# A change to a kernel

A Trainium2 kernel in Tile for eight cores. Each change is traced through the code before it is run; then its result is given, and at the end why.

## The inputs

From the reference program:

~~~python
D_MODEL = 1024
BATCH = 1
SEQ = 512
DEPTH = 2
N_MIXERS = 2
N_REC_LAYERS = (DEPTH + 1) // 2
N_ATT_LAYERS = DEPTH // 2
EPS = 1e-6
D_RNN = D_MODEL
RG_BLOCKS = 4
RG_BW = D_RNN // RG_BLOCKS
CONV_W = 4
RG_C = 8.0
H_ATT = 16
D_QK = 64
D_V = 64
D_LAT = 128
H_IDX = 8
D_IDX = 64
TOPK_MAX = 256
Q_BLOCK = 128
ATT_SCALE = D_QK ** -0.5
IDX_W_SCALE = (H_IDX ** -0.5) * (D_IDX ** -0.5)
ATT_IN_SPLITS = [H_ATT * D_QK,
                 H_ATT * D_QK + D_LAT,
                 H_ATT * D_QK + D_LAT + H_IDX * D_IDX,
                 H_ATT * D_QK + D_LAT + H_IDX * D_IDX + D_IDX]
ATT_IN_DIM = ATT_IN_SPLITS[-1] + H_IDX
NUM_BUCKETS = 32
MAX_DISTANCE = 128
MAX_EXACT = NUM_BUCKETS // 2
D_FF = 4 * D_MODEL
kernel_name = "hybrid_rglru_dsa_sqrelu_trunk"
_drawn_inputs = setup_float32
def setup_float32(seed: int = 0) -> dict:
    key = jax.random.key(0)
    ks = jax.random.split(key, 24)
    nr, na, L = N_REC_LAYERS, N_ATT_LAYERS, DEPTH
    f32 = jnp.float32
    def nrm(k, shape, scale):
        return jax.random.normal(k, shape, f32) * scale
    u = jax.random.uniform(ks[10], (nr, D_RNN), f32, 0.9, 0.999)
    return {
        "x": jax.random.normal(ks[0], (BATCH, SEQ, D_MODEL), f32),
        "norm_mix_g": 1.0 + nrm(ks[1], (L, D_MODEL), 0.02),
        "norm_mlp_g": 1.0 + nrm(ks[2], (L, D_MODEL), 0.02),
        "final_norm_g": 1.0 + nrm(ks[3], (D_MODEL,), 0.02),
        "rec_w_in": nrm(ks[4], (nr, D_MODEL, 2 * D_RNN), D_MODEL ** -0.5),
        "rec_conv_w": nrm(ks[5], (nr, CONV_W, D_RNN), CONV_W ** -0.5),
        "rec_conv_b": nrm(ks[6], (nr, D_RNN), 0.01),
        "rec_w_a": nrm(ks[7], (nr, RG_BLOCKS, RG_BW, RG_BW), RG_BW ** -0.5),
        "rec_b_a": nrm(ks[8], (nr, D_RNN), 0.01),
        "rec_w_x": nrm(ks[9], (nr, RG_BLOCKS, RG_BW, RG_BW), RG_BW ** -0.5),
        "rec_b_x": nrm(ks[11], (nr, D_RNN), 0.01),
        "rec_lambda": jnp.log(u) - jnp.log1p(-u),
        "rec_w_out": nrm(ks[12], (nr, D_RNN, D_MODEL), D_RNN ** -0.5),
        "att_w_in": nrm(ks[13], (na, D_MODEL, ATT_IN_DIM), D_MODEL ** -0.5),
        "att_kv_norm_g": 1.0 + nrm(ks[14], (na, D_LAT), 0.02),
        "att_w_uk": nrm(ks[15], (na, H_ATT, D_QK, D_LAT), D_LAT ** -0.5),
        "att_w_uv": nrm(ks[16], (na, H_ATT, D_LAT, D_V), D_LAT ** -0.5),
        "att_w_o": nrm(ks[17], (na, H_ATT * D_V, D_MODEL), (H_ATT * D_V) ** -0.5),
        "rel_bias": nrm(ks[18], (NUM_BUCKETS, H_ATT), 0.2),
        "mlp_w_up": nrm(ks[19], (L, D_MODEL, D_FF), D_MODEL ** -0.5),
        "mlp_w_down": nrm(ks[20], (L, D_FF, D_MODEL), D_FF ** -0.5),
    }
def setup_float32(seed=0):
    import zlib
    import numpy as np
    out = dict(_drawn_inputs(seed))
    spreads = {}
    factors = {'norm_mix_g': 3.211,
     'final_norm_g': 2.981,
     'rec_conv_b': 2.992,
     'rec_b_a': 8.0,
     'rec_b_x': 8.0,
     'att_kv_norm_g': 8.0,
     'rel_bias': 3.512}
    for name, (base, spread) in spreads.items():
        noise = np.random.default_rng([zlib.crc32(name.encode()), seed]).standard_normal(out[name].shape)
        drawn = base * np.exp(spread * noise) if base else spread * noise
        out[name] = __import__('jax').numpy.asarray(drawn.astype(out[name].dtype))
    for name, factor in factors.items():
        out[name] = (out[name] * factor).astype(out[name].dtype)
    return out
def setup_inputs():
    return {k: jnp.asarray(v).astype(jnp.bfloat16) for k, v in setup_float32(0).items()}
~~~

## The kernel

This version passes the check below. Lines that stand in the diff are not repeated here, as marked.

~~~python
import math
import numpy as np
import ml_dtypes
import concourse.bass as bass
from concourse import mybir
BF = mybir.dt.bfloat16
F32 = mybir.dt.float32
F16 = mybir.dt.float16
ACTF = mybir.ActivationFunctionType
ALU = mybir.AluOpType
AX = mybir.AxisListType
GROUPS = [list(range(8))]
# ... lines 13 to 18 stand in the diff
        "rec_w_a": (None, ("core_a", "core_b"), None, "hbm"),
        "rec_w_x": (None, ("core_a", "core_b"), None, "hbm"),
        "rec_b_a": (None, every),
        "rec_b_x": (None, every),
        "rec_lambda": (None, every),
        "mlp_w_up": (None, None, every),
        "mlp_w_down": (None, every, None),
    }
def _bucket_table():
    d = 511 - np.arange(1024)
    n = np.maximum(d, 0)
    nf = np.maximum(n, 1).astype(np.float32)
    large = 16 + (np.log(nf / np.float32(16)) / np.float32(math.log(8)) * np.float32(16)).astype(np.int32)
    b = np.where(n < 16, n, np.minimum(large, 31))
    t = np.zeros((33, 1024), np.float32)
    t[b, np.arange(1024)] = (d >= 0).astype(np.float32)
    t[32] = np.where(d >= 0, 0.0, NEG)
    return t.astype(ml_dtypes.bfloat16)
def _consts():
    c = np.zeros((128, 576), np.float32)
    i = np.arange(128)
    c[i, i] = 1.0
    c[i, 128 + i % 64] = 1.0
    c[:, 192:320] = (i[:, None] % 64 == i[None, :] % 64)
    c[:64, 320:448] = (i[:64, None] == i[None, :] % 64)
    c[i, 448 + 64 * (i // 64) + 63 - i % 64] = 1.0
    return c.astype(ml_dtypes.bfloat16)
def kernel(tc, ins, outs):
    nc = tc.nc
    out = outs[0]
    V, S, P, T = nc.vector, nc.scalar, nc.gpsimd, nc.tensor
    ctab = nc.inline_tensor(_consts(), name="ctab")
# ... lines 51 to 56 stand in the diff
        tc.add_manual_dep(a.ins, b.ins.name, SYNC, reason="order")
    def exchange(name, dst, src, **kw):
        reduce = "reduce" in kw
        with tc.collective(replica_groups=GROUPS, shared_outs=[dst], shared_ins=[src] if reduce else [],
                           sems=1, stream=name) as cc:
            (s,) = cc.sems
            if reduce:
                kw["op"] = ALU.add
            inc = cc.remote_dma_broadcast_einops(dst, src, remote_sem=s, **kw)
            cc.wait_inc(s, inc, acquire=[dst], acquire_for_writing=[src] if reduce else [])
    with tc.sbuf_pool(name="w", bufs=1) as wp, tc.sbuf_pool(name="tmp", bufs=2) as tp, \
            tc.psum_pool(name="ps", bufs=6) as pp, tc.psum_pool(name="pst", bufs=2) as pt:
        l0cm = tc.sbuf_pool(name="l0", bufs=1)
        lp = l0cm.__enter__()
        def mm_tile(name):
            return pp.tile([128, 512], F32, name=name, tag="mm")
        def tr_tile(name, dt=BF):
            return pt.tile([128, 1024], dt, name=name, tag="tr")
# ... lines 75 to 92 stand in the diff
        nc.sync.dma_start(out=rows[8:9, :], in_=ins["rec_conv_b"][:, bass.ds(pid * 128, 128)])
        nc.sync.dma_start(out=rows[9:10, :], in_=ins["rec_conv_b"][:, bass.ds(sib * 128, 128)])
        nc.sync.dma_start(out=rows[10:11, :], in_=ins["rec_b_a"][:, :])
# ... lines 96 to 103 stand in the diff
        for w, n in ((wa, "rec_w_a"), (wx, "rec_w_x")):
            nc.sync.dma_start(out=w[:, 0, :], in_=ins[n][0, 0, bass.ds(half * 128, 128), :])
            nc.sync.dma_start(out=w[:, 1, :], in_=ins[n][0, 0, bass.ds(128 - half * 128, 128), :])
        wout = lp.tile([128, 8, 1024], BF, name="wout")
        for h in range(2):
            nc.sync.dma_start(out=wout[:, 4 * h:4 * h + 4, :],
                              in_=ins["rec_w_out"][0].rearrange("(k p) f -> p k f", p=128)[:, 4 * h:4 * h + 4, :])
        xown = wp.tile([128, 512], BF, name="xown")
        for h in range(2):
            nc.sync.dma_start(out=xown[64 * h:64 * h + 64, :],
                              in_=ins["x"][0, bass.ds(pid * 64, 64), 512 * h:512 * h + 512])
        rel = wp.tile([33, 17], BF, name="rel")
        P.memset(rel[:], 0.0)
        P.memset(rel[32:33, :], 1.0)
# ... lines 118 to 151 stand in the diff
            for h in range(2):
# ... lines 153 to 230 stand in the diff
            ps = mm_tile("xc_ps")
            for k in range(4):
                for i in range(2):
                    T.matmul(ps[:], cdiag[:, 4 * c + k, :], xrp[:, c, i, k:k + 512], start=k + i == 0, stop=k + i == 4)
            S.activation(xc[:, c, 0, :], ps[:], ACTF.Identity, bias=prm[:, 8 + c:9 + c])
            V.scalar_tensor_tensor(xc[:, c, 1, :], ps[:], prm[:, 8 + c:9 + c], xc[:, c, 0, :], op0=ALU.add, op1=ALU.subtract)
            xc_ps.append(ps)
        ga = []
        for w in (wa, wx):
            ps = mm_tile("ga_ps")
            for c in range(2):
                for i in range(2):
                    T.matmul(ps[:], w[:, c, :], xc[:, c, i, :], start=c + i == 0, stop=c + i == 2)
            ga.append(ps)
        def f32t(name):
            return lp.tile([128, 512], F32, name=name)
        tr_, tt_, av, ti = f32t("tr_"), f32t("tt_"), f32t("av"), f32t("ti")
        S.activation(tr_[:], ga[0][:], ACTF.Tanh, bias=hb[:, 0:1], scale=0.5)
        S.activation(tt_[:], tr_[:], ACTF.Tanh, bias=sp4[:], scale=sp4[:])
        S.activation(av[:], tr_[:], ACTF.Exp, bias=nsp4[:], scale=nsp4[:])
        S.activation(ti[:], ga[1][:], ACTF.Tanh, bias=hb[:, 1:2], scale=0.5)
        gs, gel = f32t("gs"), f32t("gel")
        gin = f32t("gin")
        V.tensor_tensor(gin[:], g_ps[:], rrow[:], op=ALU.mult)
        P.tensor_tensor(gs[:], gin[:], gin[:], op=ALU.mult)
        P.tensor_scalar(gs[:], gs[:], 0.044715, 1.0, op0=ALU.mult, op1=ALU.add)
        P.tensor_tensor(gs[:], gs[:], gin[:], op=ALU.mult)
        S.activation(gs[:], gs[:], ACTF.Tanh, scale=0.7978845608028654)
        V.scalar_tensor_tensor(gel[:], gs[:], 1.0, gin[:], op0=ALU.add, op1=ALU.mult)
        w2, ix, hs = f32t("w2"), f32t("ix"), f32t("hs")
# ... lines 261 to 266 stand in the diff
        V.tensor_tensor_scan(hs[:], av[:], ix[:], 0.0, op0=ALU.mult, op1=ALU.add)
        V.scalar_tensor_tensor(hs[:], hs[:], 0.5, gel[:], op0=ALU.mult, op1=ALU.mult)
# ... lines 269 to 285 stand in the diff
            junk = tp.tile([128, 512], F32, name=name + "j", tag="junk")
            ss = tp.tile([128, 1], F32, name=name + "ss", tag="ss")
# ... lines 288 to 294 stand in the diff
            r = own_rstd(xs, name)
            x32 = tp.tile([128, 512], F32, name=name + "x", tag="x32")
            V.scalar_tensor_tensor(x32[:], xs[:], r[:], g[:], op0=ALU.mult, op1=ALU.mult)
            parts = []
            hi = tp.tile([128, 512], BF, name=name + "hi", tag="nhi")
            S.copy(hi[:], x32[:])
            parts.append(hi)
            if lo:
                lw = tp.tile([128, 512], BF, name=name + "lo", tag="nlo")
                V.tensor_tensor(lw[:], x32[:], hi[:], op=ALU.subtract)
                parts.append(lw)
            res = []
            for i, p in enumerate(parts):
                ps = tr_tile(name + "tp")
                for j in range(4):
                    T.transpose(ps[:, j * 128:(j + 1) * 128], p[:, j * 128:(j + 1) * 128], ident)
                o = big().tile([128, 2, 4, 64], BF, name=f"{name}T{i}")
                (S.copy if i else V.tensor_copy)(o[:].rearrange("p h j t -> p j h t"),
# ... lines 313 to 319 stand in the diff
            for i, src in enumerate(o):
                for h in range(2):
                    gat = big().tile([128, 8, 4, 64], BF, name=f"gat{l}{i}{h}", tag=f"gat{i}{h}")
                    exchange(f"ag{l}{i}{h}", gat[:].rearrange("p r j t -> p r (j t)"),
                             src[:, h].rearrange("p j t -> p (j t)"), repeat="R p f -> S p R f")
                    pieces.append((h, gat))
            np_ = len(pieces)
            hid = big().tile([128, 4, 1 + split, 4, 8, 16], BF, name=f"hid{l}", tag="hid")
            ups = [mm_tile(f"up{f}") for f in range(4)]
# ... lines 329 to 335 stand in the diff
                    up(f, n)
# ... lines 337 to 342 stand in the diff
                    return t.rearrange("p (s m a) -> p s m a", s=8, m=4)
                def hv(i):
                    return hid[:, f, i].rearrange("p m s a -> p s m a")
                if split:
                    h32 = tp.tile([128, 512], F32, name="h32", tag="h32")
                    V.tensor_tensor(h32[:], rl[:], rl[:], op=ALU.mult)
                    S.copy(hv(0), perm(h32[:]))
                    V.tensor_tensor(hv(1), perm(h32[:]), hv(0), op=ALU.subtract)
                else:
                    V.tensor_tensor(hv(0), perm(rl[:]), perm(rl[:]), op=ALU.mult)
            pd = F32 if split else BF
            red = big().tile([128, 512], pd, name=f"red{l}")
            for c in (0, 2, 1, 3):
                part = big().tile([128, 4, 256], pd, name=f"part{l}{c}", tag=f"part{c}")
                for m in range(4):
                    ps = mm_tile("dn_ps")
                    for i in range(1 + split):
                        for f in range(4):
                            T.matmul(ps[:, 0:256], hid[:, f, i, m], wdn[l][:, f, c * 256:(c + 1) * 256],
                                     start=i + f == 0, stop=i + f == 3 + split)
                    if m % 2:
                        S.copy(part[:, m, :], ps[:, 0:256])
                    else:
                        V.tensor_copy(part[:, m, :], ps[:, 0:256])
                h, cc = c // 2, c % 2
                exchange(f"rs{l}{c}", red[64 * h:64 * h + 64, 256 * cc:256 * cc + 256], part[:], reduce="R (S a) m n -> S (m a) n")
            xnew = big().tile([128, 512], F32, name=f"xm{l}")
            V.tensor_tensor(xnew[:], xs[:], red[:], op=ALU.add)
            return xnew
        x1 = wp.tile([128, 512], F32, name="x1")
        ps = proj([yT[:, 0], yT[:, 1]], wout, "mix0")
        V.tensor_tensor(x1[:], ps[:], xown[:], op=ALU.add)
# ... lines 375 to 394 stand in the diff
        P.tensor_tensor(a16[:], aTs[0], aTs[1], op=ALU.add)
        kidup = ap.tile([128, 8, 2, 64], BF, name="kidup", tag="part2")
        for b in range(2):
            P.tensor_copy(kidup[:, :, b, :], watt[:, :, 1664:1728])
        c_ps, ki_ps = mm_tile("c_ps"), mm_tile("ki_ps")
        for i in range(2):
            for k in range(8):
                T.matmul(ki_ps[:, 0:64], kidup[:, k, :, :], aTs[i][:, k, :], start=i + k == 0, stop=i + k == 8)
        for k in range(8):
            T.matmul(c_ps[:, 0:64], watt[:, k, 1024:1152], a16[:, k, :], start=k == 0, stop=k == 7)
        ki = ap.tile([128, 64], F32, name="ki")
        V.tensor_copy(ki[:], ki_ps[:, 0:64])
        kig = ap.tile([128, 8, 64], F32, name="kig")
        exchange("eki", kig[:], ki[:], repeat="R p t -> S p R t")
        csq = ap.tile([128, 64], F32, name="csq")
# ... lines 410 to 416 stand in the diff
        exchange("eck", ckg[:], ck[:], repeat="R p t -> S p R t")
        qi = ap.tile([128, 4, 64], F32, name="qi")
        qi_ps = mm_tile("qi_ps")
        for i in range(4):
            for l in range(2):
                for k in range(8):
                    T.matmul(qi_ps[:, i * 64:(i + 1) * 64], watt[:, k, 1152 + i * 128:1280 + i * 128], aTs[l][:, k, :],
                             start=l + k == 0, stop=l + k == 8)
        S.copy(qi[:].rearrange("p i t -> p (i t)"), qi_ps[:, 0:256])
        aTd = ap.tile([128, 2, 8, 2, 64], BF, name="aTd", tag="part0")
        for l in range(2):
            for b in range(2):
                P.tensor_copy(aTd[:, l, :, b, :], aTs[l])
        wi_ps = mm_tile("wi_ps")
        for l in range(2):
            for k in range(8):
                T.matmul(wi_ps[:, 0:8], aTd[:, l, k, :, :], watt[:, k, 1728:1736], start=l + k == 0, stop=l + k == 8)
        wis = ap.tile([128, 8], F32, name="wis")
        S.copy(wis[:], wi_ps[:, 0:8])
        wd = ap.tile([128, 4, 64], F32, name="wd")
        for h2 in range(2):
            for i2 in range(2):
                for b in range(2):
                    h = 4 * i2 + 2 * b + h2
                    V.tensor_scalar(wd[64 * b:64 * b + 64, 2 * h2 + i2, :], ident2[64 * b:64 * b + 64, :],
                                    wis[64 * b:64 * b + 64, h:h + 1], None, op0=ALU.mult)
        sc_ps = mm_tile("sc_ps")
        for h2 in range(2):
            for i2 in range(2):
                n = 2 * h2 + i2
                ps = mm_tile("dot_ps")
                T.matmul(ps[:], qi[64 * h2:64 * h2 + 64, 2 * i2:2 * i2 + 2, :], kig[64 * h2:64 * h2 + 64],
                         start=True, stop=True)
                rd = tp.tile([128, 512], F32, name="rd", tag="rd")
                if n % 2:
# ... lines 452 to 461 stand in the diff
            V.match_replace(sc[(r + 1) % 2][:], m8[:], sc[r % 2][:], REPL)
        mneg = ap.tile([64, 512], BF, name="mneg")
        V.tensor_scalar(mneg[:], sc[0][:], -2e38, NEG, op0=ALU.is_gt, op1=ALU.mult)
        qT = ap.tile([128, 8, 64], F16, name="qT")
        q_ps = mm_tile("q_ps")
        for i in range(8):
            for k in range(8):
                T.matmul(q_ps[:, i * 64:(i + 1) * 64], watt[:, k, i * 128:(i + 1) * 128], a16[:, k, :],
                         start=k == 0, stop=k == 7)
        S.copy(qT[:].rearrange("p i t -> p (i t)"), q_ps[:])
        kvs = ap.tile([128, 1], F32, name="kvs")
        P.tensor_scalar(kvs[:], prm[:, 13:14], 0.125, 0.0, op0=ALU.mult, op1=ALU.add)
        ql = ap.tile([128, 16, 64], F16, name="ql")
        qlv = ql[:].rearrange("p (i b) t -> p b i t", b=2)
        for b in range(2):
            ps = mm_tile("ql_ps")
            for i in range(8):
                T.matmul(ps[:, i * 64:(i + 1) * 64], wuk[64 * b:64 * b + 64, i, :], qT[64 * b:64 * b + 64, i, :],
                         start=True, stop=True)
            S.activation(qlv[:, b], ps[:].rearrange("p (i t) -> p i t", i=8), ACTF.Copy, scale=kvs[:])
        cT = ap.tile([128, 4, 128], F16, name="cT")
        ps = tr_tile("ct_ps", F16)
        for j in range(4):
            T.transpose(ps[:, j * 128:(j + 1) * 128], ckg[:, 2 * j:2 * j + 2, :], ident16[:])
        S.copy(cT[:].rearrange("p j c -> p (j c)"), ps[:, 0:512])
        pT = ap.tile([128, 4, 8, 128], F16, name="pT", tag="hid")
        for i in range(8):
            ps = mm_tile("lg_ps")
            T.matmul(ps[:], ql[:, 2 * i:2 * i + 2, :], ckg[:], start=True, stop=False)
            T.matmul(ps[:], flip, bias[:, i, :], start=False, stop=False)
            T.matmul(ps[:], dup, mneg[:], start=False, stop=True)
            nm = tp.tile([128, 1], F32, name="nm", tag="nm")
            V.tensor_reduce(nm[:], ps[:], axis=AX.X, op=ALU.max, negate=True)
            pe = tp.tile([128, 512], F16, name="pe", tag="pe")
            sm = tp.tile([128, 1], F32, name="sm", tag="sm")
            S.activation(pe[:], ps[:], ACTF.Exp, bias=nm[:], accum_out=sm[:])
            rc = tp.tile([128, 1], F32, name="rc", tag="rc")
            V.reciprocal(rc[:], sm[:])
            pn = tp.tile([128, 512], F16, name="pn", tag="pn")
            V.tensor_scalar(pn[:], pe[:], rc[:], None, op0=ALU.mult)
            tps = tr_tile("pt_ps", F16)
            for j in range(4):
                T.transpose(tps[:, j * 128:(j + 1) * 128], pn[:, j * 128:(j + 1) * 128], ident16[:])
            src = tps[:, 0:512].rearrange("p (j x) -> p j x", j=4)
            if i % 2:
                V.tensor_copy(pT[:, :, i, :], src)
            else:
                S.copy(pT[:, :, i, :], src)
        ol = ap.tile([128, 16, 64], F16, name="ol")
        for g in range(2):
            ps = mm_tile("ol_ps")
            for j in range(4):
                T.matmul(ps[:], cT[:, j, :], pT[:, j, 4 * g:4 * g + 4, :].rearrange("p i x -> p (i x)"),
                         start=j == 0, stop=j == 3)
            S.activation(ol[:, 8 * g:8 * g + 8, :].rearrange("p h t -> p (h t)"), ps[:], ACTF.Copy, scale=prm[:, 13:14])
        oT = ap.tile([128, 8, 64], F16, name="oT")
        o_ps = mm_tile("o_ps")
        for i in range(8):
            for b in range(2):
                T.matmul(o_ps[64 * b:64 * b + 64, i * 64:(i + 1) * 64], wuv[:, 2 * i + b, :], ol[:, 2 * i + b, :],
                         start=True, stop=True)
        V.tensor_copy(oT[:].rearrange("p i t -> p (i t)"), o_ps[:])
        x3 = ap.tile([128, 512], F32, name="x3")
        ps = proj([oT[:]], wo, "mix1")
        V.tensor_tensor(x3[:], ps[:], x2[:], op=ALU.add)
        x4 = mlp(x3, 1)
        r = own_rstd(x4, "f")
        fo = ap.tile([128, 512], BF, name="fo")
        V.scalar_tensor_tensor(fo[:], x4[:], r[:], gfin[:], op0=ALU.mult, op1=ALU.mult)
        fg = ap.tile([128, 8, 512], BF, name="fg", tag="big8")
        exchange("fin", fg[:], fo[:], repeat="R p f -> S p R f")
        ov = out[0].rearrange("(r t) (h f) -> h t r f", r=8, h=2)
        for h in range(2):
            nc.sync.dma_start(out=ov[h], in_=fg[64 * h:64 * h + 64])
        apcm.__exit__(None, None, None)
~~~

## The check

Each version is built for the chip and then run in the instruction-level simulator with its race detector on. The run must end, and the outputs must be finite and agree with the reference within bounds. A version can fail by a data race, a semaphore race, a deadlock, NaN or inf, wrong values, a read of memory that it has not written, or a refusal by the build. The simulator fills memory that was never written with NaN and refuses most reads of bytes that still belong to an earlier tile. Tile gives a tile its slot at its first write; tiles of one tag take their slots in the order in which the code first writes them, while other ready work may be reordered; a deadlock over slots is found when the kernel is built.

## Change 1, to the kernel above

~~~diff
--- before.py
+++ after.py
@@ -13,6 +13,7 @@
 EPS = 1e-6
 NEG = -1e30
 REPL = -3e38
+LNEXP = "natural_log_exp_and_others"
 def input_shard_spec():
     every = ("core_a", "core_b", "hbm")
     return {
@@ -51,6 +52,8 @@
     btab = nc.inline_tensor(_bucket_table(), name="btab")
     vscr = nc.dram_tensor("vscr", [17, 576], BF)
     pid = nc.sync.partition_id()
+    pid_a = nc.scalar.partition_id()
+    sib_a = (pid_a // 2) * 2 + (1 - pid_a % 2)
     sib = (pid // 2) * 2 + (1 - pid % 2)
     SYNC = mybir.DependencyInfo(mybir.DependencyClass.Sync, mybir.DependencyReason.DATA)
     def after(a, b):
@@ -75,18 +78,21 @@
         cst = wp.tile([128, 576], BF, name="cst")
         nc.sync.dma_start(out=cst[:], in_=ctab[:, :])
         ident, ident2, dup, flip = cst[:, 0:128], cst[:, 128:192], cst[0:64, 320:448], cst[:, 448:576]
-        xt = []
-        for t in range(4):
-            a = lp.tile([128, 1024], BF, name=f"xt{t}")
-            nc.sync.dma_start(out=a[:], in_=ins["x"][0, t * 128:(t + 1) * 128, :])
-            xt.append(a)
+        rows = wp.tile([64, 128], BF, name="rows")
+        V.memset(rows[:], 0.0)
+        rowm = wp.tile([16, 128], BF, name="rowm")
+        S.dma_start(out=rowm[0:8, :], in_=ins["norm_mix_g"][0].rearrange("(k p) -> k p", p=128))
+        xt = lp.tile([128, 4, 1024], BF, name="xt")
         win = lp.tile([128, 8, 384], BF, name="win")
         wi = ins["rec_w_in"][0].rearrange("(k p) f -> p k f", p=128)
-        nc.sync.dma_start(out=win[:, :, 0:128], in_=wi[:, :, bass.ds(pid * 128 + 1024, 128)])
-        nc.sync.dma_start(out=win[:, :, 128:256], in_=wi[:, :, bass.ds(sib * 128 + 1024, 128)])
-        nc.sync.dma_start(out=win[:, :, 256:384], in_=wi[:, :, bass.ds(pid * 128, 128)])
-        rows = wp.tile([64, 128], BF, name="rows")
-        P.memset(rows[:], 0.0)
+        def load_win(c, lo, k0, k1):
+            S.dma_start(out=win[:, k0:k1, c * 128:c * 128 + 128], in_=wi[:, k0:k1, bass.ds(lo, 128)])
+        for q in range(4):
+            nc.sync.dma_start(out=xt[:, :, 256 * q:256 * q + 256],
+                              in_=ins["x"][0, :, 256 * q:256 * q + 256].rearrange("(t p) f -> p t f", p=128))
+            if q % 2 == 0:
+                load_win(0, pid_a * 128 + 1024, 2 * q, 2 * q + 4)
+                load_win(1, sib_a * 128 + 1024, 2 * q, 2 * q + 4)
         cw = ins["rec_conv_w"][0]
         nc.sync.dma_start(out=rows[0:4, :], in_=cw[:, bass.ds(pid * 128, 128)])
         nc.sync.dma_start(out=rows[4:8, :], in_=cw[:, bass.ds(sib * 128, 128)])
@@ -96,8 +102,7 @@
         nc.sync.dma_start(out=rows[11:12, :], in_=ins["rec_b_x"][:, :])
         nc.sync.dma_start(out=rows[12:13, :], in_=ins["rec_lambda"][:, :])
         nc.sync.dma_start(out=rows[13:14, :], in_=ins["att_kv_norm_g"][:, :])
-        nc.sync.dma_start(out=rows[16:32, :], in_=ins["norm_mix_g"].rearrange("l (k p) -> (l k) p", p=128))
-        nc.sync.dma_start(out=rows[32:48, :], in_=ins["norm_mlp_g"].rearrange("l (k p) -> (l k) p", p=128))
+        load_win(2, pid_a * 128, 0, 8)
         wa = wp.tile([128, 2, 128], BF, name="wa")
         wx = wp.tile([128, 2, 128], BF, name="wx")
         half = pid % 2
@@ -118,34 +123,6 @@
         nc.sync.dma_start(out=rel[0:32, 0:16], in_=ins["rel_bias"][:, :])
         bwin = wp.tile([33, 576], BF, name="bwin")
         nc.sync.dma_start(out=bwin[:], in_=btab[:, bass.ds(448 - pid * 64, 576)])
-        late = []
-        wup, wdn = [], []
-        def load_mlp(l):
-            u = wp.tile([128, 8, 512], BF, name=f"wup{l}")
-            a = nc.sync.dma_start(out=u[:], in_=ins["mlp_w_up"][l].rearrange("(k p) f -> p k f", p=128))
-            d = wp.tile([128, 4, 1024], BF, name=f"wdn{l}")
-            b = nc.sync.dma_start(out=d[:], in_=ins["mlp_w_down"][l].rearrange("(k p) f -> p k f", p=128))
-            wup.append(u)
-            wdn.append(d)
-            return [a, b]
-        load_mlp(0)
-        watt = wp.tile([128, 8, 1736], BF, name="watt")
-        wai = ins["att_w_in"][0].rearrange("(k p) f -> p k f", p=128)
-        for k in range(4):
-            late.append(nc.sync.dma_start(out=watt[:, 2 * k:2 * k + 2, :], in_=wai[:, 2 * k:2 * k + 2, :]))
-        wuk = wp.tile([128, 8, 128], BF, name="wuk")
-        late.append(nc.sync.dma_start(out=wuk[:], in_=ins["att_w_uk"][0].rearrange("(i b) d c -> (b d) i c", b=2)))
-        wuv = wp.tile([128, 16, 64], BF, name="wuv")
-        late.append(nc.sync.dma_start(out=wuv[:], in_=ins["att_w_uv"][0].rearrange("h c v -> c h v")))
-        wo = wp.tile([128, 8, 1024], BF, name="wo")
-        for h in range(2):
-            late.append(nc.sync.dma_start(out=wo[:, 4 * h:4 * h + 4, :],
-                                          in_=ins["att_w_o"][0].rearrange("(k p) f -> p k f", p=128)[:, 4 * h:4 * h + 4, :]))
-        late += load_mlp(1)
-        gfin = wp.tile([128, 512], BF, name="gfin")
-        for h in range(2):
-            late.append(nc.sync.dma_start(out=gfin[64 * h:64 * h + 64, :],
-                                          in_=ins["final_norm_g"][512 * h:512 * h + 512].unsqueeze(0).to_broadcast([64, 512])))
         grow = []
         for n, l in (("norm_mlp_g", 0), ("norm_mix_g", 1), ("norm_mlp_g", 1)):
             g = wp.tile([128, 512], BF, name=f"grow{len(grow)}")
@@ -153,78 +130,122 @@
                 nc.sync.dma_start(out=g[64 * h:64 * h + 64, :],
                                   in_=ins[n][l:l + 1, 512 * h:512 * h + 512].to_broadcast([64, 512]))
             grow.append(g)
+        wup, wdn = [], []
+        def load_mlp(l):
+            u = wp.tile([128, 8, 512], BF, name=f"wup{l}")
+            d = wp.tile([128, 4, 1024], BF, name=f"wdn{l}")
+            wup.append(u)
+            wdn.append(d)
+            us = ins["mlp_w_up"][l].rearrange("(k p) f -> p k f", p=128)
+            ds = ins["mlp_w_down"][l].rearrange("(k p) f -> p k f", p=128)
+            r = [nc.sync.dma_start(out=u[:, 4 * h:4 * h + 4], in_=us[:, 4 * h:4 * h + 4]) for h in range(2)]
+            return r + [nc.sync.dma_start(out=d[:, 2 * h:2 * h + 2], in_=ds[:, 2 * h:2 * h + 2]) for h in range(2)]
+        load_mlp(0)
+        watt = wp.tile([128, 8, 1736], BF, name="watt")
+        wuk = wp.tile([128, 8, 128], BF, name="wuk")
+        wuv = wp.tile([128, 16, 64], BF, name="wuv")
+        wo = wp.tile([128, 8, 1024], BF, name="wo")
+        gfin = wp.tile([128, 512], BF, name="gfin")
+        wai = ins["att_w_in"][0].rearrange("(k p) f -> p k f", p=128)
+        def load_watt(k, *deps):
+            a = nc.sync.dma_start(out=watt[:, 2 * k:2 * k + 2, :], in_=wai[:, 2 * k:2 * k + 2, :])
+            for d in deps:
+                after(a, d)
+        def load_att(dep):
+            after(nc.sync.dma_start(out=wuk[:], in_=ins["att_w_uk"][0].rearrange("(i b) d c -> (b d) i c", b=2)), dep)
+            nc.sync.dma_start(out=wuv[:], in_=ins["att_w_uv"][0].rearrange("h c v -> c h v"))
+        def load_wo(dep):
+            for h in range(2):
+                after(nc.sync.dma_start(out=wo[:, 4 * h:4 * h + 4, :],
+                                        in_=ins["att_w_o"][0].rearrange("(k p) f -> p k f", p=128)[:, 4 * h:4 * h + 4, :]), dep)
+        def load_fin(dep):
+            for h in range(2):
+                after(nc.sync.dma_start(out=gfin[64 * h:64 * h + 64, :],
+                                        in_=ins["final_norm_g"][512 * h:512 * h + 512].unsqueeze(0).to_broadcast([64, 512])), dep)
         epsc = wp.tile([128, 1], F32, name="epsc")
         P.memset(epsc[:], EPS)
         pair = wp.tile([128, 128], F32, name="pair")
-        P.tensor_copy(pair[:], cst[:, 192:320])
+        P.tensor_scalar(pair[:], cst[:, 192:320], 1.0 / 1024, 0.0, op0=ALU.mult, op1=ALU.add)
         ones = wp.tile([128, 128], F32, name="ones")
-        P.memset(ones[:], 1.0)
+        P.memset(ones[:], 1.0 / 128)
+        ident32 = wp.tile([128, 128], F32, name="ident32")
+        P.tensor_copy(ident32[:], ident)
+        ident16 = wp.tile([128, 128], F16, name="ident16")
+        P.tensor_copy(ident16[:], ident)
+        def warm(n, w=512):
+            ps = mm_tile("warm")
+            for _ in range(n):
+                T.matmul(ps[:, 0:w], junkw[:, 0:128], junkw[:, 0:w], start=True, stop=True)
+        junkw = wp.tile([128, 512], BF, name="junkw")
+        V.memset(junkw[:], 0.0)
+        warm(10)
+        gps = tr_tile("gps")
+        T.transpose(gps[:, 0:16], rowm[:], ident[0:16, 0:16])
+        gcol = wp.tile([128, 8], F32, name="gcol")
+        V.tensor_copy(gcol[:], gps[:, 0:8])
+        def rstd_of(ss_ap, n, name):
+            ln = tp.tile([128, n], F32, name=name + "ln", tag=f"ln{n}")
+            S.activation(ln[:], ss_ap, ACTF.Ln, bias=epsc[:])
+            r = tp.tile([128, n], F32, name=name + "r", tag=f"rs{n}")
+            S.activation(r[:], ln[:], ACTF.Exp, scale=-0.5)
+            return r
+        xT = lp.tile([128, 2, 8, 512], BF, name="xT")
+        xr_ps = [mm_tile(f"xr_ps{c}") for c in range(2)]
+        g_ps = mm_tile("g_ps")
+        def in_proj(k, c, ps):
+            for i in range(2):
+                T.matmul(ps[:], win[:, k, c * 128:c * 128 + 128], xT[:, i, k, :], start=i + k == 0, stop=i + k == 8)
+        for k in range(8):
+            xps = tr_tile("xps")
+            for t in range(4):
+                T.transpose(xps[:, t * 128:(t + 1) * 128], xt[:, t, k * 128:(k + 1) * 128], ident)
+            S.activation(xT[:, 0, k, :], xps[:, 0:512], ACTF.Copy, scale=gcol[:, k:k + 1])
+            V.scalar_tensor_tensor(xT[:, 1, k, :], xps[:, 0:512], gcol[:, k:k + 1], xT[:, 0, k, :],
+                                   op0=ALU.mult, op1=ALU.subtract)
+            if k:
+                for c in range(2):
+                    in_proj(k - 1, c, xr_ps[c])
+        for c in range(2):
+            in_proj(7, c, xr_ps[c])
         prm_ps = tr_tile("prm_ps")
         T.transpose(prm_ps[:, 0:64], rows[:], ident[0:64, 0:64])
         prm = wp.tile([128, 64], F32, name="prm")
         V.tensor_copy(prm[:], prm_ps[:, 0:64])
         spl = wp.tile([128, 1], F32, name="spl")
         S.activation(spl[:], prm[:, 12:13], ACTF.Softplus, scale=-1.0)
-        sp4 = wp.tile([128, 1], F32, name="sp4")
-        V.tensor_scalar(sp4[:], spl[:], 4.0, None, op0=ALU.mult)
-        nsp4 = wp.tile([128, 1], F32, name="nsp4")
-        V.tensor_scalar(nsp4[:], spl[:], -4.0, None, op0=ALU.mult)
-        hb = wp.tile([128, 2], F32, name="hb")
-        V.tensor_scalar(hb[:], prm[:, 10:12], 0.5, None, op0=ALU.mult)
-        cdiag = lp.tile([128, 8, 128], BF, name="cdiag")
-        for i in range(8):
-            V.tensor_scalar(cdiag[:, i, :], ident, prm[:, i:i + 1], None, op0=ALU.mult)
-        ident16 = wp.tile([128, 128], F16, name="ident16")
-        P.tensor_copy(ident16[:], ident)
-        ident32 = wp.tile([128, 128], F32, name="ident32")
-        P.tensor_copy(ident32[:], ident)
-        wih = lp.tile([128, 8, 384], BF, name="wih")
-        wil = lp.tile([128, 8, 384], BF, name="wil")
-        for k in range(8):
-            V.tensor_scalar(wih[:, k, :], win[:, k, :], prm[:, 16 + k:17 + k], None, op0=ALU.mult)
-            V.scalar_tensor_tensor(wil[:, k, :], win[:, k, :], prm[:, 16 + k:17 + k], wih[:, k, :],
-                                   op0=ALU.mult, op1=ALU.subtract)
-        def rstd_of(ss_ap, n, count, name):
-            ln = tp.tile([128, n], F32, name=name + "ln", tag=f"ln{n}")
-            S.activation(ln[:], ss_ap, ACTF.Ln, bias=epsc[:], scale=1.0 / count)
-            r = tp.tile([128, n], F32, name=name + "r", tag=f"rs{n}")
-            S.activation(r[:], ln[:], ACTF.Exp, scale=-0.5)
-            return r
-        hT = lp.tile([128, 8, 512], BF, name="hT")
+        S.preload_act_table_set(LNEXP)
         ss4 = wp.tile([128, 4], F32, name="ss4")
         for t in range(4):
             junk = tp.tile([128, 1024], BF, name="junk", tag="junk")
-            S.activation(junk[:], xt[t][:], ACTF.Square, accum_out=ss4[:, t:t + 1])
-        for k in range(8):
-            xps = tr_tile("xps")
-            for t in range(4):
-                T.transpose(xps[:, t * 128:(t + 1) * 128], xt[t][:, k * 128:(k + 1) * 128], ident)
-            if k % 2:
-                V.tensor_copy(hT[:, k, :], xps[:, 0:512])
-            else:
-                S.copy(hT[:, k, :], xps[:, 0:512])
-        r4 = rstd_of(ss4[:], 4, 1024, "r4")
+            S.activation(junk[:], xt[:, t, :], ACTF.Square, accum_out=ss4[:, t:t + 1])
+        r4s = wp.tile([128, 4], F32, name="r4s")
+        V.tensor_scalar(r4s[:], ss4[:], 1.0 / 1024, None, op0=ALU.mult)
+        r4 = rstd_of(r4s[:], 4, "r4")
         rr_ps = mm_tile("rr_ps")
         for t in range(4):
             T.matmul(rr_ps[:, t * 128:(t + 1) * 128], r4[:, t:t + 1].to_broadcast([128, 128]), ident32[:],
                      start=True, stop=True)
+        S.preload_act_table_set("exp_and_others")
         rrow = lp.tile([128, 512], F32, name="rrow")
         S.copy(rrow[:], rr_ps[:])
-        def in_proj(lo, name):
-            ps = mm_tile(name)
-            for i, w in enumerate((wih, wil)):
-                for k in range(8):
-                    T.matmul(ps[:], w[:, k, lo:lo + 128], hT[:, k, :], start=i + k == 0, stop=i + k == 8)
-            return ps
+        cdiag = lp.tile([128, 8, 128], BF, name="cdiag")
+        for i in range(8):
+            V.tensor_scalar(cdiag[:, i, :], ident, prm[:, i:i + 1], None, op0=ALU.mult)
+        sp4 = wp.tile([128, 1], F32, name="sp4")
+        P.tensor_scalar(sp4[:], spl[:], 4.0, 0.0, op0=ALU.mult, op1=ALU.add)
+        nsp4 = wp.tile([128, 1], F32, name="nsp4")
+        P.tensor_scalar(nsp4[:], spl[:], -4.0, 0.0, op0=ALU.mult, op1=ALU.add)
+        hb = wp.tile([128, 2], F32, name="hb")
+        P.tensor_scalar(hb[:], prm[:, 10:12], 0.5, 0.0, op0=ALU.mult, op1=ALU.add)
         xrp = lp.tile([128, 2, 2, 516], BF, name="xrp")
         P.memset(xrp[:], 0.0)
         for c in range(2):
-            ps = in_proj(c * 128, "xr_ps")
             x32 = tp.tile([128, 512], F32, name="x32", tag="x32")
-            V.tensor_tensor(x32[:], ps[:], rrow[:], op=ALU.mult)
+            V.tensor_tensor(x32[:], xr_ps[c][:], rrow[:], op=ALU.mult)
             S.copy(xrp[:, c, 0, 3:515], x32[:])
             V.tensor_tensor(xrp[:, c, 1, 3:515], x32[:], xrp[:, c, 0, 3:515], op=ALU.subtract)
-        g_ps = in_proj(256, "g_ps")
+        for k in range(8):
+            in_proj(k, 2, g_ps)
         xc = lp.tile([128, 2, 2, 512], BF, name="xc")
         xc_ps = []
         for c in range(2):
@@ -261,6 +282,7 @@
         V.tensor_tensor(w2[:], av[:], av[:], op=ALU.mult)
         V.scalar_tensor_tensor(w2[:], w2[:], 1.0, tt_[:], op0=ALU.add, op1=ALU.mult)
         S.activation(w2[:], w2[:], ACTF.Sqrt, scale=0.25)
+        S.preload_act_table_set(LNEXP)
         P.tensor_scalar(ti[:], ti[:], 1.0, 0.0, op0=ALU.add, op1=ALU.add)
         V.scalar_tensor_tensor(ix[:], xc_ps[0][:], prm[:, 8:9], ti[:], op0=ALU.add, op1=ALU.mult)
         V.tensor_tensor(ix[:], w2[:], ix[:], op=ALU.mult)
@@ -269,17 +291,17 @@
         y = lp.tile([128, 2, 512], BF, name="y")
         S.copy(y[:, 0, :], hs[:])
         ylast = V.tensor_tensor(y[:, 1, :], hs[:], y[:, 0, :], op=ALU.subtract)
-        for l in late:
-            after(l, ylast)
+        load_watt(0)
         yT = lp.tile([128, 2, 8, 64], BF, name="yT")
         exchange("e1", yT[:], y[:], rearrange="R p a (S t) -> S p a R t")
+        last = {}
         def proj(lhs, w, name):
             ps = mm_tile(name)
             n = len(lhs)
             for h in range(2):
                 for i, l in enumerate(lhs):
                     for k in range(8):
-                        T.matmul(ps[64 * h:64 * h + 64, :], l[:, k, :], w[:, k, 512 * h:512 * h + 512],
+                        last["proj"] = T.matmul(ps[64 * h:64 * h + 64, :], l[:, k, :], w[:, k, 512 * h:512 * h + 512],
                                  start=i + k == 0, stop=i + k == n + 6)
             return ps
         def own_rstd(xs, name):
@@ -288,7 +310,7 @@
             S.activation(junk[:], xs[:], ACTF.Square, accum_out=ss[:])
             ps = mm_tile(name + "ps")
             T.matmul(ps[:, 0:1], pair[:], ss[:], start=True, stop=True)
-            return rstd_of(ps[:, 0:1], 1, 1024, name)
+            return rstd_of(ps[:, 0:1], 1, name)
         def big():
             return ap
         def own_norm_T(xs, g, name, lo=True):
@@ -313,7 +335,7 @@
                                                  ps[:, 0:512].rearrange("p (j h t) -> p j h t", j=4, h=2))
                 res.append(o)
             return res
-        def mlp(xs, l):
+        def mlp(xs, l, hook=lambda a: None):
             split = l == 0
             o = own_norm_T(xs, grow[2 * l], f"m{l}", lo=split)
             pieces = []
@@ -329,7 +351,7 @@
             def up(f, n):
                 h, gat = pieces[n]
                 for j in range(4):
-                    T.matmul(ups[f][:], wup[l][:, 4 * h + j, f * 128:(f + 1) * 128], gat[:, :, j, :],
+                    last["up"] = T.matmul(ups[f][:], wup[l][:, 4 * h + j, f * 128:(f + 1) * 128], gat[:, :, j, :],
                              start=n + j == 0, stop=n == np_ - 1 and j == 3)
             for n in range(np_ // 2):
                 for f in range(4):
@@ -337,6 +359,8 @@
             for f in range(4):
                 for n in range(np_ // 2, np_):
                     up(f, n)
+                if f == 0:
+                    hook(last["up"])
                 rl = tp.tile([128, 512], F32, name="rl", tag="rl")
                 S.activation(rl[:], ups[f][:], ACTF.Relu)
                 def perm(t):
@@ -375,20 +399,25 @@
         l0cm.__exit__(None, None, None)
         apcm = tc.sbuf_pool(name="ap", bufs=1, reuse_waits="tile")
         ap = apcm.__enter__()
-        x2 = mlp(x1, 0)
+        load_watt(1, last["proj"])
+        load_watt(2, last["proj"])
+        bias = ap.tile([128, 8, 512], BF, name="bias", tag="big8")
+        cm = ap.tile([64, 512], BF, name="cm")
         vb = ap.tile([17, 576], BF, name="vb")
         for a, n in ((0, 512), (512, 64)):
             ps = mm_tile("v_ps")
             T.matmul(ps[0:17, 0:n], rel[:], bwin[:, a:a + n], start=True, stop=True)
             S.copy(vb[:, a:a + n], ps[0:17, 0:n])
         nc.sync.dma_start(out=vscr[:, :], in_=vb[:])
-        bias = ap.tile([128, 8, 512], BF, name="bias", tag="big8")
-        v0 = vscr[:, :]
-        for b in range(2):
-            nc.sync.dma_start(out=bias[64 * b:64 * b + 64],
-                              in_=bass.AP(v0.tensor, b * 576, [[1, 64], [1152, 8], [1, 512]]))
-        cm = ap.tile([64, 512], BF, name="cm")
-        nc.sync.dma_start(out=cm[:], in_=bass.AP(v0.tensor, 16 * 576, [[1, 64], [1, 512]]))
+        def hook0(dep):
+            load_watt(3, dep)
+            load_att(dep)
+            v0 = vscr[:, :]
+            for b in range(2):
+                nc.sync.dma_start(out=bias[64 * b:64 * b + 64],
+                                  in_=bass.AP(v0.tensor, b * 576, [[1, 64], [1152, 8], [1, 512]]))
+            nc.sync.dma_start(out=cm[:], in_=bass.AP(v0.tensor, 16 * 576, [[1, 64], [1, 512]]))
+        x2 = mlp(x1, 0, hook0)
         aT = own_norm_T(x2, grow[1], "a")
         aTs = [t[:].rearrange("p h j t -> p (h j) t") for t in aT]
         a16 = ap.tile([128, 8, 64], F16, name="a16")
@@ -410,7 +439,7 @@
         S.activation(csq[:], c_ps[:, 0:64], ACTF.Square)
         css = mm_tile("css")
         T.matmul(css[:, 0:64], ones[:], csq[:], start=True, stop=True)
-        cr = rstd_of(css[:, 0:64], 64, 128, "cr")
+        cr = rstd_of(css[:, 0:64], 64, "cr")
         ck = ap.tile([128, 64], F16, name="ck")
         V.tensor_tensor(ck[:], c_ps[:, 0:64], cr[:], op=ALU.mult)
         ckg = ap.tile([128, 8, 64], F16, name="ckg")
@@ -452,10 +481,14 @@
                     V.tensor_scalar(rd[:], ps[:], 0.0, None, op0=ALU.max)
                 else:
                     S.activation(rd[:], ps[:], ACTF.Relu)
-                T.matmul(sc_ps[0:64, :], wd[:, n, :], rd[:], start=n == 0, stop=False)
+                last["sc"] = T.matmul(sc_ps[0:64, :], wd[:, n, :], rd[:], start=n == 0, stop=False)
         sc = [ap.tile([64, 512], F32, name=f"sc{i}") for i in range(2)]
         T.matmul(sc_ps[0:64, :], flip[0:64, 0:64], cm[:], start=False, stop=True)
         V.tensor_copy(sc[0][:], sc_ps[0:64, :])
+        load_wo(last["sc"])
+        fin = load_mlp(1)
+        after(fin[0], last["sc"])
+        load_fin(last["sc"])
         for r in range(16):
             m8 = tp.tile([64, 8], F32, name="m8", tag="m8")
             V.max(m8[:], sc[r % 2][:])
~~~

### Trace

1. Hunks in order.
 - `LNEXP`: a name.
 - `pid_a`, `sib_a`: scalar-queue copies of the core index.
 - Loads: `rows` memset moves to V; new `rowm` [16,128]; `xt` becomes one [128,4,1024] tile; `win` loads move to the S queue in k-halves.
 - `rows[16:48]` loads go; `load_win(2)` is added.
 - `late` goes; the loaders become functions with `after` edges.
 - `pair` and `ones` absorb 1/1024 and 1/128; `junkw`, `warm`, `gps`, `gcol` are new.
 - `xT` (hi/lo) replaces `hT`, `wih`, `wil`; `in_proj` is per k; `r4s` is new; table preloads are added.
 - `last`, `hook0`: bias table and loads move before or into mlp 0; `wo`, mlp 1 and `gfin` loads move after the scores.

2. `xt` and `win`. For q=0 the DMA writes `xt[:, :, 0:256]` from x columns 0 to 255 as p t f, shape [128,4,256] on both sides. q=3 writes 768 to 1023. Transpose k=0 reads `xt[:, t, 0:128]`, k=7 reads 896:1024, all covered. `load_win` for c=0 and 1 runs at q=0 (k 0 to 3) and q=2 (k 4 to 7); c=2 covers k 0 to 7. The offsets are pid * 128 + 1024, sib * 128 + 1024 and pid * 128, as in the removed lines. Every byte of `win` has a writer.

3. `rowm`. Who writes its rows? The only writer is `S.dma_start(out=rowm[0:8, :], in_=ins["norm_mix_g"][0].rearrange("(k p) -> k p", p=128))`: 1024 values make 8 rows, partitions 0 to 7. The read is `T.transpose(gps[:, 0:16], rowm[:], ident[0:16, 0:16])`, over all 16 partitions. Do rows 8 to 15 get a value elsewhere? The memset beside it is `V.memset(rows[:], 0.0)`, a different tile. The omitted lines 96 to 103, 118 to 151 and the rest appear in the diff where touched, and no other line names `rowm`, a name that the change introduces. So partitions 8 to 15, 128 bf16 each, are read unwritten.

4. Could this be harmless because only `gps[:, 0:8]` is copied to `gcol`? The transpose instruction still consumes those bytes. The Trainium skill describes a PE transpose as a matmul with identity in transpose mode. If the sum is taken arithmetically, NaN times zero from k=8 to 15 also spoils columns 0 to 7, then `gcol`, `xT` and everything after. If values pass through, columns 8 to 15 of `gps` are NaN. Either way, the first offence is the read. It does not depend on schedule: `rowm` has a fresh slot in the bufs=1 pool `wp`, which nothing earlier initialises.

5. `rows` and `prm`. Rows 16 to 47 now hold zeros from the memset, so the 64-row transpose reads only written data. Do readers of `prm` still use columns 16 and up? The `wih`/`wil` lines that did are removed; printed uses are columns 0 to 13.

6. Layer-0 arithmetic. `xT[:,0,k]` is g·x rounded to bf16, `xT[:,1,k]` the remainder, so the gain has moved from weight to activation. The V op takes one PSUM tensor (`xps`), one SBUF tensor and a pointer scalar, within the limit of one PSUM tensor input. In `in_proj`, start is at i=k=0 and stop at i+k==8, which only i=1, k=7 meets. k=3 in the middle sets neither. The two `xr_ps` groups are interleaved, but each is a [128,512] fp32 tile, 2048 bytes, its own bank, so one group's first matmul does not clear the other's bits.

7. Slots of tag "mm" (6), by first write: warm 0, xr0 1, xr1 2, rr 3, g 4, xc0 5, xc1 takes 0 after the warm matmuls; ga0 and ga1 take slots freed once the reads of `rr_ps` and `xr_ps` finish. None of those reads needs a later tile, so no cycle. Tag "tr": `gps`, eight `xps`, `prm_ps` rotate over two, each evacuated by S and V. `junkw` is memset before `warm(10)`, whose results are never read.

8. Scaling. `rstd_of` loses its count; `pair` holds 1/1024, `ones` 1/128, `r4s` is `ss4`/1024, so each Ln still sees mean plus eps. All three call sites drop the argument. The preloads change the active table; whether the builder adds loads around reordered activations is not printed, though the skill says the compiler back end normally places a load before every activation that needs one.

9. Removed `late` edges: they delayed weight loads for timing. The new loads write `watt` in slices k=0 to 3 at `load_watt(0)`, (1), (2) and in `hook0`, all before `kidup` reads `watt`. `wuk`, `wuv` are loaded in `hook0` before `ql`; `wo` and mlp 1 come before `proj([oT[:]], wo, ...)` and `mlp(x3, 1)`. `wup[1]` is appended before it is indexed. `grow` keeps its order.

10. `hook0`: could an SP wait on `last["up"]` block what that matmul needs? up f=0 needs `gat` pieces and `wup[0]`, all traced earlier; no cycle appears. `vscr` is written from `vb` before `bias` and `cm` read it, and Tile derives that dependence. `bias` (tag "big8") is first written before `fg`, as its later users require.

11. Space: `xT` 16384 bytes replaces `hT` 8192 plus `wih`, `wil` 6144 each, a saving of 4096; `rowm` 256, `junkw` 1024, `gcol` 32, `r4s` 16 are smaller.

12. Weighing. The certain fault is step 3: rows 8 to 15 of `rowm` are transposed without ever being written, early in the program and on every schedule. NaN spreading from it would be the consequence. Everything else closed, apart from the unprinted behaviour of the preloads. The forecast is a failure on an unwritten read.

Verdict before the run: it reads memory that it has not written, or goes out of bounds (chance of passing: 7 in 100).

### Result

The version passed the check.

## Why change 1 passed

A near version was refused by the build:

~~~text
AssertionError: tensor_scalar on nc.gpsimd: op0=add and op1=pow must each be one of bypass, add, subtract, mult, max, min, is_equal, is_gt, is_ge, is_le, is_lt, the Pool engine's TENSOR_SCALAR op set (neuron-cc: NCC_IXCG966 "Instruction engine check failed (Pool)"; a bit-vector op pair is a Vector-engine-only form there, NCC_IBIR766). not_equal and the bit-vector ops run on nc.vector.tensor_scalar; divide, pow, mod and abs_max on neither engine's tensor_scalar
~~~

From that version to this one (the hunks that bear on the fault; 3 others are left out):

~~~diff
--- before.py
+++ after.py
@@ -184,6 +185,8 @@
         V.tensor_copy(gcol[:], gps[:, 0:8])
         def rstd_of(ss_ap, n, name):
+            ln = tp.tile([128, n], F32, name=name + "ln", tag=f"ln{n}")
+            S.activation(ln[:], ss_ap, ACTF.Ln, bias=epsc[:])
             r = tp.tile([128, n], F32, name=name + "r", tag=f"rs{n}")
-            P.tensor_scalar(r[:], ss_ap, EPS, -0.5, op0=ALU.add, op1=ALU.pow)
+            S.activation(r[:], ln[:], ACTF.Exp, scale=-0.5)
             return r
         xT = lp.tile([128, 2, 8, 512], BF, name="xT")
@@ -277,5 +282,6 @@
         V.tensor_tensor(w2[:], av[:], av[:], op=ALU.mult)
         V.scalar_tensor_tensor(w2[:], w2[:], 1.0, tt_[:], op0=ALU.add, op1=ALU.mult)
-        P.tensor_scalar(w2[:], w2[:], 0.25, 0.5, op0=ALU.mult, op1=ALU.pow)
+        S.activation(w2[:], w2[:], ACTF.Sqrt, scale=0.25)
+        S.preload_act_table_set(LNEXP)
         P.tensor_scalar(ti[:], ti[:], 1.0, 0.0, op0=ALU.add, op1=ALU.add)
         V.scalar_tensor_tensor(ix[:], xc_ps[0][:], prm[:, 8:9], ti[:], op0=ALU.add, op1=ALU.mult)
~~~

The weakest place is `rowm`, [16,128]. The only DMA into it fills `rowm[0:8, :]`, yet `T.transpose(gps[:, 0:16], rowm[:], ident[0:16, 0:16])` reads all 16 partitions. The checker's stated rule fills never-written memory with NaN and refuses most reads of bytes that still belong to an earlier tile. `rowm` is a single-use tile of the first pool, so no earlier tile owned those bytes.

The transpose puts partition r in column r of `gps`, so the unwritten rows end in columns 8 to 15. `V.tensor_copy(gcol[:], gps[:, 0:8])` never reads them. The Trainium skill says a 2-byte transpose overwrites and never accumulates, so a later transpose into that slot does not add to them. The run passed, so columns 0 to 7 were not spoiled in the simulator; stale bytes on a chip were not run.

The near version was refused at build for `pow` on `nc.gpsimd`. The pair add and pow in the message is the line `P.tensor_scalar(r[:], ss_ap, EPS, -0.5, op0=ALU.add, op1=ALU.pow)`. Here `ACTF.Ln` and `ACTF.Exp` replace it, and `ACTF.Sqrt` replaces the second Pool `pow`, on `w2`. The ScalarE form also lets `rstd_of` take `ps[:, 0:1]` and `css[:, 0:64]` from PSUM, which the skill says GpSimd cannot read.

The trace in hindsight. Steps 3 and 4 found a real read of unwritten bytes, but step 4 closed with "Either way, the first offence is the read". That assumed the read alone is refused. The check does list a read of unwritten memory among the failures, but the mechanism it prints for bytes that were never written is the NaN fill; the refusal it prints is for bytes that still belong to an earlier tile. For this PE transpose the value had to be followed to a consumer. Step 4's own second branch, NaN in columns 8 to 15, ends at `gps[:, 0:8]` and is harmless; it was set aside.

Its first branch treated the transpose as a sum in which NaN times zero spoils every column. The skill describes identity as an operand but also a separate transpose mode that writes the input dtype uncast; it does not state what a NaN does, and the pass rules the spreading out for the simulator only. Step 12 then called the fault certain on every schedule. The recounts in steps 6 and 11 hold, including the 4096 bytes saved; step 7's "each evacuated by S and V" is loose, since `gps` and `prm_ps` are read by V alone. No second fault was named.

To carry over. When a new PE transpose reads a partly filled tile in fresh memory, follow the unwritten rows to their output columns and see whether any line reads those columns before forecasting a failure. When arithmetic stays on or moves to Pool, check its operation set and whether any operand is in PSUM.
